# A change to a kernel

A Trainium2 kernel in Tile for eight cores. Each change is traced through the code before it is run; then its result is given, and at the end why.

## The inputs

From the reference program:

~~~python
D_MODEL = 1024
BATCH = 1
SEQ = 512
DEPTH = 1
CHUNK = 64
EPS = 1e-6
POOL_WINDOWS = (2, 4, 8, 16)
POOL_WIDTH = D_MODEL
POOL_GROUP = POOL_WIDTH // len(POOL_WINDOWS)
LRU_WIDTH = D_MODEL
LRU_BLOCKS = 16
LRU_BLOCK = LRU_WIDTH // LRU_BLOCKS
CONV_WIDTH = 4
LRU_C = 8.0
SB_HEADS = 8
SB_HEAD_DIM = 128
SB_WIDTH = SB_HEADS * SB_HEAD_DIM
Q_BLOCK = 128
N_BRANCH = 3
IN_COLS = POOL_WIDTH + LRU_WIDTH + 3 * SB_WIDTH + N_BRANCH * D_MODEL
D_FF = ((8 * D_MODEL + 3 * 256 - 1) // (3 * 256)) * 256
kernel_name = "hybrid_pool_rglru_stickbreak_block"
_drawn_inputs = setup_float32
def setup_float32(seed: int = 0) -> dict:
    key = jax.random.key(0)
    ks = jax.random.split(key, 24)
    f32 = jnp.float32
    nrm = lambda k, shape, s: jax.random.normal(k, shape, f32) * s
    u = jax.random.uniform(ks[13], (DEPTH, LRU_WIDTH), f32, minval=0.9, maxval=0.999)
    p = u ** (1.0 / LRU_C)
    lru_lambda = jnp.log(p) - jnp.log1p(-p)
    return {
        "x": nrm(ks[0], (BATCH, SEQ, D_MODEL), 1.0),
        "norm_mix": 1.0 + nrm(ks[1], (DEPTH, D_MODEL), 0.02),
        "w_in": nrm(ks[2], (DEPTH, D_MODEL, IN_COLS), D_MODEL ** -0.5),
        "b_gate": nrm(ks[3], (DEPTH, N_BRANCH * D_MODEL), 0.01),
        "w_pool": nrm(ks[4], (DEPTH, len(POOL_WINDOWS), POOL_GROUP, POOL_GROUP), POOL_GROUP ** -0.5),
        "pool_scale": 1.0 + nrm(ks[5], (DEPTH, POOL_WIDTH), 0.1),
        "conv_w": nrm(ks[6], (DEPTH, CONV_WIDTH, LRU_WIDTH), CONV_WIDTH ** -0.5),
        "conv_b": nrm(ks[7], (DEPTH, LRU_WIDTH), 0.01),
        "w_rg": nrm(ks[8], (DEPTH, LRU_BLOCKS, LRU_BLOCK, LRU_BLOCK), LRU_BLOCK ** -0.5),
        "b_rg": nrm(ks[9], (DEPTH, LRU_WIDTH), 0.01),
        "w_ig": nrm(ks[10], (DEPTH, LRU_BLOCKS, LRU_BLOCK, LRU_BLOCK), LRU_BLOCK ** -0.5),
        "b_ig": nrm(ks[11], (DEPTH, LRU_WIDTH), 0.01),
        "lru_lambda": lru_lambda,
        "q_norm": 1.0 + nrm(ks[14], (DEPTH, SB_HEAD_DIM), 0.02),
        "k_norm": 1.0 + nrm(ks[15], (DEPTH, SB_HEAD_DIM), 0.02),
        "w_branch": nrm(ks[16], (DEPTH, N_BRANCH, D_MODEL, D_MODEL), D_MODEL ** -0.5),
        "w_out": nrm(ks[17], (DEPTH, D_MODEL, D_MODEL), D_MODEL ** -0.5),
        "norm_ffn": 1.0 + nrm(ks[18], (DEPTH, D_MODEL), 0.02),
        "w_ffn_gate": nrm(ks[19], (DEPTH, D_MODEL, D_FF), D_MODEL ** -0.5),
        "w_ffn_up": nrm(ks[20], (DEPTH, D_MODEL, D_FF), D_MODEL ** -0.5),
        "w_ffn_down": nrm(ks[21], (DEPTH, D_FF, D_MODEL), D_FF ** -0.5),
    }
def setup_float32(seed=0):
    import zlib
    import numpy as np
    out = dict(_drawn_inputs(seed))
    spreads = {}
    factors = {'norm_mix': 3.849,
     'b_gate': 8.0,
     'b_rg': 56.405,
     'b_ig': 48.043,
     'q_norm': 8.0,
     'k_norm': 8.0,
     'norm_ffn': 4.571,
     'conv_b': 6.204}
    for name, (base, spread) in spreads.items():
        noise = np.random.default_rng([zlib.crc32(name.encode()), seed]).standard_normal(out[name].shape)
        drawn = base * np.exp(spread * noise) if base else spread * noise
        out[name] = __import__('jax').numpy.asarray(drawn.astype(out[name].dtype))
    for name, factor in factors.items():
        out[name] = (out[name] * factor).astype(out[name].dtype)
    return out
def setup_inputs():
    return {k: jnp.asarray(v).astype(jnp.bfloat16) for k, v in setup_float32(0).items()}
~~~

## The kernel

This version passes the check below.

~~~python
import numpy as np
import ml_dtypes
import concourse.bass as bass
from concourse import mybir
BF = mybir.dt.bfloat16
F32 = mybir.dt.float32
ACT = mybir.ActivationFunctionType
OP = mybir.AluOpType
ALL8 = ("core_a", "core_b", "hbm")
def input_shard_spec():
    return {
        "w_branch": (None, None, None, ALL8),
        "conv_w": (None, None, ALL8),
        "conv_b": (None, ALL8),
        "w_rg": (None, ALL8, None, None),
        "w_ig": (None, ALL8, None, None),
        "b_rg": (None, ALL8),
        "b_ig": (None, ALL8),
        "lru_lambda": (None, ALL8),
        "w_out": (None, None, ALL8),
        "norm_ffn": (None, ALL8),
        "w_ffn_gate": (None, None, ALL8),
        "w_ffn_up": (None, None, ALL8),
        "w_ffn_down": (None, None, ALL8),
    }
def _constants():
    ident = np.eye(128, dtype=np.float32)
    q = np.arange(128)
    mask = np.where(q[None, :] >= q[:, None], 1e30, 0.0).astype(np.float32)
    bands = np.zeros((4, 128, 272), np.float32)
    tp = np.arange(128)[:, None]
    t = np.arange(128)[None, :]
    for g, w in enumerate((2, 4, 8, 16)):
        inwin = (tp <= t) & (tp > t - w)
        bands[g, :, 0:128] = np.where(inwin, 1.0 / np.minimum(t + 1, w), 0.0) - (tp == t)
        bands[g, :, 128:256] = np.where(inwin, 1.0 / w, 0.0) - (tp == t)
        bands[g, :, 256:272] = np.where(tp - 128 > t[:, :16] - w, 1.0 / w, 0.0)
    c = np.concatenate([ident, mask], axis=1)
    return c.astype(ml_dtypes.bfloat16), bands.astype(ml_dtypes.bfloat16)
def kernel(tc, ins, outs):
    nc = tc.nc
    out = outs[0]
    x = ins["x"]
    w_in = ins["w_in"]
    PE, DVE, SC, GP, SP = nc.tensor, nc.vector, nc.scalar, nc.gpsimd, nc.sync
    cst_np, bands_np = _constants()
    cst_d = nc.inline_tensor(cst_np, name="cst_im")
    bands_d = nc.inline_tensor(bands_np, name="cst_bands")
    ET = mybir.EngineType
    order = tc.manual_schedule(engines={ET.PE, ET.Activation, ET.DVE, ET.Pool, ET.SP})
    with order, tc.sbuf_pool(name="sb", bufs=1) as sb, tc.sbuf_pool(name="wk", bufs=2) as wk, tc.psum_pool(name="ps", bufs=8) as pp:
        def psum(shape, dtype=F32):
            return pp.tile(shape, dtype, name="ps", tag="ps")
        eps = sb.tile([128, 3], F32, name="eps")
        DVE.memset(eps[:, 0:1], 1e-6)
        DVE.memset(eps[:, 1:2], 128e-6)
        DVE.memset(eps[:, 2:3], 1.0)
        zero = sb.tile([128, 512], BF, name="zero", tag="zero")
        DVE.memset(zero[:], 0.0)
        xt = [sb.tile([128, 1024], BF, name=f"xt{t}", tag=f"xt{t}") for t in range(4)]
        lamc = sb.tile([128, 1], BF, name="lamc")
        cst = sb.tile([128, 256], BF, name="cst")
        ident = cst[:, 0:128]
        cmask = cst[:, 128:256]
        vA = sb.tile([8, 128], BF, name="vA")
        dmy = sb.tile([128, 4], F32, name="dmy")
        def load_x(e, t):
            e.dma_start(out=xt[t][:], in_=x[0, t * 128:(t + 1) * 128, :])
        load_x(SP, 0)
        SC.dma_start(out=lamc[:], in_=ins["lru_lambda"][0].rearrange("(p o) -> p o", o=1))
        GP.dma_start(out=cst[:], in_=cst_d[:, :])
        load_x(SC, 2)
        load_x(SP, 1)
        load_x(SP, 3)
        SC.activation(dmy[:, 0:1], eps[:, 0:1], ACT.Softplus)
        GP.dma_start(out=vA[:], in_=ins["norm_mix"][0].rearrange("(k p) -> k p", p=128))
        vB = sb.tile([10, 128], BF, name="vB")
        GP.dma_start(out=vB[0:4, :], in_=ins["conv_w"][0])
        GP.dma_start(out=vB[4:5, :], in_=ins["conv_b"][:, :])
        GP.dma_start(out=vB[5:6, :], in_=ins["b_rg"][:, :])
        GP.dma_start(out=vB[6:7, :], in_=ins["b_ig"][:, :])
        pid = SP.partition_id()
        w4 = sb.tile([128, 8, 4, 128], BF, name="w4", tag="w4")
        wl = sb.tile([128, 8, 128], BF, name="wl")
        wgt = sb.tile([128, 3, 8, 128], BF, name="wgt")
        def load_cols(dst, c0):
            SP.dma_start(out=dst, in_=w_in[0, :, bass.ds(pid * 128 + c0, 128)].rearrange("(k p) c -> p k c", p=128))
        SP.dma_start(out=vB[7:10, :], in_=ins["b_gate"][0].rearrange("(b c) -> b c", b=3)[:, bass.ds(pid * 128, 128)])
        for i in range(2):
            SP.dma_start(out=w4[:, 4 * i:4 * i + 4, 1, :],
                         in_=w_in[0, 512 * i:512 * i + 512, bass.ds(pid * 128 + 3072, 128)].rearrange("(k p) c -> p k c", p=128))
        load_cols(w4[:, :, 0, :], 2048)
        load_cols(wl[:], 1024)
        load_cols(w4[:, :, 3, :], 0)
        load_cols(w4[:, :, 2, :], 4096)
        gq2 = sb.tile([128, 2], BF, name="gq2")
        gnf = sb.tile([128, 1], F32, name="gnf")
        nfc = sb.tile([128, 1], BF, name="nfc")
        vC = sb.tile([4, 256], BF, name="vC")
        for i, n in enumerate(("q_norm", "k_norm")):
            GP.dma_start(out=gq2[:, i:i + 1], in_=ins[n][0].rearrange("(p o) -> p o", o=1))
        wrc = sb.tile([128, 2, 64], BF, name="wrc")
        GP.dma_start(out=wrc[:, 0, :], in_=ins["w_rg"][0].rearrange("h i j -> (h i) j"))
        GP.dma_start(out=wrc[:, 1, :], in_=ins["w_ig"][0].rearrange("h i j -> (h i) j"))
        GP.dma_start(out=vC[:], in_=ins["pool_scale"][0].rearrange("(g j) -> g j", g=4))
        GP.dma_start(out=nfc[:], in_=ins["norm_ffn"][0].rearrange("(p o) -> p o", o=1))
        band = sb.tile([128, 272], BF, name="band")
        SP.dma_start(out=band[:], in_=bands_d[bass.ds(pid // 2, 1), :, :].rearrange("o p c -> p (o c)"))
        wpl = sb.tile([128, 8, 256], BF, name="wpl")
        SP.dma_start(out=wpl[:], in_=ins["w_pool"][0].rearrange("g (ii p) j -> p (g ii) j", p=128))
        for b in (2, 0, 1):
            load_cols(wgt[:, b, :, :], 5120 + 1024 * b)
        wb = [sb.tile([128, 8, 128], BF, name=f"wb{b}") for b in range(3)]
        SP.dma_start(out=wb[2][:], in_=ins["w_branch"][0, 2].rearrange("(p k) c -> p k c", k=8))
        SP.dma_start(out=wb[0][:].rearrange("p (g h) c -> p g (h c)", h=2),
                     in_=ins["w_branch"][0, 0].rearrange("(g p h) c -> p g (h c)", g=4, h=2))
        SP.dma_start(out=wb[1][:], in_=ins["w_branch"][0, 1].rearrange("(p k) c -> p k c", k=8))
        wo = sb.tile([128, 8, 128], BF, name="wo")
        wfg = sb.tile([128, 8, 384], BF, name="wfg")
        wfu = sb.tile([128, 8, 352], BF, name="wfu")
        wfd = sb.tile([128, 22, 128], BF, name="wfd", tag="w4")
        def load_wfg(i, e=GP):
            ks = (slice(0, 4), slice(4, 8))[i]
            e.dma_start(out=wfg[:, ks, 0:352], in_=ins["w_ffn_gate"][0].rearrange("(p k) c -> p k c", k=8)[:, ks, :])
        def load_wfu(i, e):
            e.dma_start(out=wfu[:, 4 * i:4 * i + 4, :],
                        in_=ins["w_ffn_up"][0].rearrange("(p k) c -> p k c", k=8)[:, 4 * i:4 * i + 4, :])
        def load_ffn_down():
            rows = ins["w_ffn_down"][0].rearrange("(R f) c -> R f c", R=8)
            for j in range(3):
                nb = 8 if j < 2 else 6
                GP.dma_start(out=wfd[:, 8 * j:8 * j + nb, :].rearrange("p b c -> p (b c)"),
                             in_=rows[:, 128 * j:128 * j + 16 * nb, :].rearrange("R (a b) c -> R a (b c)", b=nb))
        onesq = sb.tile([128, 128], BF, name="onesq")
        DVE.memset(onesq[:], 1.0)
        onesc = onesq[:, 0:1]
        c4 = sb.tile([128, 2], F32, name="c4")
        sp = sb.tile([128, 1], F32, name="sp")
        SC.activation(sp[:], lamc[:], ACT.Softplus, scale=-1.0)
        SC.activation(dmy[:, 1:2], eps[:, 0:1], ACT.Abs_reciprocal_sqrt)
        pw = psum([128, 512])
        for i in range(7):
            PE.matmul(pw[:], zero[:, 0:128], zero[:], start=True, stop=True)
        ss = sb.tile([128, 4], F32, name="ss")
        rstd = sb.tile([128, 4], F32, name="rstd")
        rsb = sb.tile([128, 4], BF, name="rsb")
        epf = sb.tile([128, 4], F32, name="epf")
        epb = sb.tile([128, 4], BF, name="epb")
        R = sb.tile([128, 512], BF, name="R")
        gA = sb.tile([128, 8], F32, name="gA")
        gqk = sb.tile([128, 1], F32, name="gqk")
        wri = sb.tile([128, 2, 128], BF, name="wri")
        ul = sb.tile([128, 516], BF, name="ul")
        Pt = [sb.tile([128, 128 * (i + 1) + 1], F32, name=f"P{i}") for i in range(4)]
        hT = sb.tile([128, 8, 512], BF, name="hT", tag="hT")
        def tsl(t):
            return slice(t * 128, (t + 1) * 128)
        def sumsq(t):
            junk = wk.tile([128, 1024], BF, name="junk", tag="th")
            if t % 2 == 1:
                SC.activation(junk[:], xt[t][:], ACT.Square, accum_out=ss[:, t:t + 1])
            else:
                DVE.scalar_tensor_tensor(junk[:], xt[t][:], 1.0, xt[t][:], OP.mult, OP.mult, accum_out=ss[:, t:t + 1])
        def ht_mm(h, q):
            pt = psum([128, 2, 256])
            for j in range(2):
                for t in (2 * h, 2 * h + 1):
                    PE.matmul(pt[:, j, tsl(t - 2 * h)], xt[t][:, tsl(2 * q + j)], ident, start=True, stop=True)
            return pt
        def ht_ev(h, q, pt, act):
            hs = slice(h * 256, (h + 1) * 256)
            if act:
                for j in range(2):
                    k = q * 2 + j
                    SC.activation(hT[:, k, hs], pt[:, j, :], ACT.Copy, scale=gA[:, k:k + 1])
            else:
                DVE.tensor_tensor(hT[:, 2 * q:2 * q + 2, hs], pt[:], gA[:, 2 * q:2 * q + 2].unsqueeze(2).broadcast_to([128, 2, 256]), OP.mult)
        def eps_cols(h):
            c = slice(2 * h, 2 * h + 2)
            DVE.tensor_scalar(epf[:, c], ss[:, c], 128e-6 / 1024, 128e-12, OP.mult, OP.add)
            DVE.tensor_copy(epb[:, c], epf[:, c])
        sumsq(0)
        sumsq(1)
        pA = psum([128, 8], BF)
        PE.transpose(pA[:], vA[:], ident[0:8, 0:8])
        DVE.tensor_copy(gA[:], pA[:])
        p0 = [ht_mm(0, q) for q in range(4)]
        for q in range(4):
            ht_ev(0, q, p0[q], q % 2 == 1)
        p1 = [ht_mm(1, q) for q in range(4)]
        xeT = sb.tile([128, 512], BF, name="xeT")
        xe = sb.tile([128, 4, 128], BF, name="xe", tag="zero")
        for q in range(4):
            ht_ev(1, q, p1[q], q == 1)
        sumsq(3)
        eps_cols(0)
        sumsq(2)
        DVE.tensor_scalar(c4[:, 0:1], sp[:], 4.0, None, OP.mult)
        DVE.scalar_tensor_tensor(gqk[:], gq2[:, 0:1], -1.0, gq2[:, 1:2], OP.mult, OP.mult)
        vec = sb.tile([128, 10], F32, name="vec")
        cdg = sb.tile([128, 4, 128], BF, name="cdg")
        GP.memset(ul[:, 0:4], 0.0)
        GP.memset(wri[:], 0.0)
        pid_gp = GP.partition_id()
        for t in range(4):
            GP.tensor_copy(xe[:, t, :], xt[t][:, bass.ds(pid_gp * 128, 128)])
        for j in range(2):
            for h in range(2):
                GP.tensor_copy(wri[h * 64:(h + 1) * 64, j, h * 64:(h + 1) * 64], wrc[h * 64:(h + 1) * 64, j, :])
        for i in range(4):
            GP.memset(Pt[i][:, 128 * (i + 1):128 * (i + 1) + 1], 1.0)
        def hsl(h):
            return slice(h * 256, (h + 1) * 256)
        def lru_consts():
            pB = psum([128, 10], BF)
            PE.transpose(pB[:], vB[:], ident[0:10, 0:10])
            DVE.tensor_copy(vec[:], pB[:])
        def conv_consts():
            for j in range(4):
                DVE.tensor_scalar(cdg[:, j, :], ident, vec[:, j:j + 1], None, OP.mult)
        def proj_half(p, w_, h, ks=range(8)):
            for k in ks:
                PE.matmul(p, w_[k], hT[:, k, hsl(h)], start=(k == 0), stop=(k == 7))
        xc = sb.tile([128, 512], BF, name="xc")
        trg = sb.tile([128, 2, 512], F32, name="trg", tag="trg")
        la = sb.tile([128, 512], F32, name="la", tag="xt0")
        dd = sb.tile([128, 512], F32, name="dd", tag="xt1")
        lw = sb.tile([128, 512], F32, name="lw", tag="xt2")
        lb = sb.tile([128, 512], F32, name="lb", tag="xt3")
        rsm = sb.tile([128, 512], F32, name="rsm")
        ylru = sb.tile([128, 512], BF, name="ylru")
        wl_ = [wl[:, k, :] for k in range(8)]
        wq_ = [w4[:, k, 0, :] for k in range(8)]
        wk_ = [w4[:, k, 1, :] for k in range(8)]
        qkT = sb.tile([128, 2, 512], BF, name="qkT")
        sqk = sb.tile([128, 2, 512], BF, name="sqk")
        rk = sb.tile([128, 512], F32, name="rk")
        rq = sb.tile([128, 4], F32, name="rq")
        uT = sb.tile([128, 4, 128], BF, name="uT")
        vT = sb.tile([128, 4, 128], BF, name="vT")
        tiny = sb.tile([128, 1], F32, name="tiny")
        GP.memset(tiny[:], 1e-24)
        GP.tensor_copy(gnf[:], nfc[:])
        def tok_proj(p_, t, c):
            for k in range(8):
                PE.matmul(p_, hT[:, k, tsl(t)], w4[:, k, c, :], start=(k == 0), stop=(k == 7))
        wms = {}
        zs = {}
        def att_z(i):
            n = (i + 1) * 128
            z = psum([128, 512])
            PE.matmul(z[:, 0:n], qkT[:, 0, tsl(i)], qkT[:, 1, 0:n], start=True, stop=i > 1)
            if i < 2:
                PE.matmul(z[:, i * 128:n], ident, cmask, start=False, stop=True)
            zs[i] = z
        keeps = {}
        def att_s(i):
            n = (i + 1) * 128
            keeps[i] = keep = sb.tile([128, 512], F32, name=f"keep{i}")
            SC.activation(keep[:, 0:n], zs[i][:, 0:n], ACT.Sigmoid, scale=rq[:, i:i + 1])
            if i > 1:
                GP.affine_select(keep[:, i * 128:n], keep[:, i * 128:n], [[-1, 128]], OP.is_gt, 1.0, base=0, channel_multiplier=1)
        def att_w(i, hook=None):
            n = (i + 1) * 128
            keep = keeps[i]
            P = Pt[i]
            DVE.tensor_tensor_scan(P[:, 0:n][:, ::-1], keep[:, 0:n][:, ::-1], keep[:, 0:n][:, ::-1], 1.0, OP.mult, OP.bypass)
            if hook:
                hook()
            w = sb.tile([128, n], BF, name=f"w{i}")
            DVE.tensor_tensor(w[:, 0:n], P[:, 1:n + 1], P[:, 0:n], OP.subtract)
            wms[i] = w
        wTs = {}
        pws = {}
        def att_tr(i):
            n = (i + 1) * 128
            pw = psum([128, 512], BF)
            for j in range(i + 1):
                PE.transpose(pw[:, tsl(j)], wms[i][:, tsl(j)], ident)
            pws[i] = pw
        def att_tev(i, eng=SC):
            n = (i + 1) * 128
            wTs[i] = sb.tile([128, 512], BF, name=f"wT{i}")
            if eng is SC:
                SC.copy(wTs[i][:, 0:n], pws[i][:, 0:n])
            else:
                DVE.tensor_copy(wTs[i][:, 0:n], pws[i][:, 0:n])
        ysb = sb.tile([128, 512], BF, name="ysb")
        def att_av(i):
            po = psum([128, 128])
            for j in range(i + 1):
                PE.matmul(po[:], vT[:, j, :], wTs[i][:, tsl(j)], start=(j == 0), stop=(j == i))
            DVE.tensor_copy(ysb[:, tsl(i)], po[:])
        hold = sb.tile([1, 4], BF, name="hold")
        pT_pool = sb.tile([128, 512], BF, name="pTpool")
        def pool_mean():
            pb = psum([128, 512])
            for t in range(4):
                o = t * 128
                PE.matmul(pb[:, o:o + 128], uT[:, t, :], band[:, 0:128] if t == 0 else band[:, 128:256], start=True, stop=(t == 0))
                if t > 0:
                    PE.matmul(pb[:, o:o + 16], uT[:, t - 1, :], band[:, 256:272], start=False, stop=True)
            return pb
        tg = [sb.tile([128, 512], F32, name=f"tg{b}") for b in range(3)]
        pgs = {}
        def gate(b, h):
            gate_mm(b, h)
            gate_ev(b, h)
        def gate_mm(b, h, ks=range(8)):
            if ks[0] == 0:
                pgs[(b, h)] = psum([128, 256])
            pg = pgs[(b, h)]
            for k in ks:
                PE.matmul(pg[:], wgt[:, b, k, :], hT[:, k, hsl(h)], start=(k == 0), stop=(k == 7))
        def gate_ev(b, h):
            DVE.tensor_tensor(tg[b][:, hsl(h)], pgs[(b, h)][:], R[:, hsl(h)], OP.mult)
            SC.activation(tg[b][:, hsl(h)], tg[b][:, hsl(h)], ACT.Sigmoid, bias=vec[:, 7 + b:8 + b])
        vcc = sb.tile([128, 8], F32, name="vcc")
        yp = sb.tile([128, 2, 8, 32], BF, name="yp")
        def scale_c():
            pC = psum([128, 8], BF)
            for h in range(2):
                PE.transpose(pC[:, 4 * h:4 * h + 4], vC[:, h::2], ident[0:4, 0:4])
            DVE.tensor_copy(vcc[:].rearrange("p (g h) -> p h g", h=2), pC[:].rearrange("p (h g) -> p h g", h=2))
        def pool_mm():
            py = psum([128, 8, 64])
            for h in range(2):
                for g in range(4):
                    for ii in range(2):
                        PE.matmul(py[:, 2 * g + h, :], wpl[:, 2 * g + ii, h::2], epl[:, 2 * g + ii, :], start=(ii == 0), stop=(ii == 1))
            return py
        def pool_ev(py, h):
            DVE.tensor_tensor(yp[:, h], py[:, :, 32 * h:32 * h + 32], vcc[:].unsqueeze(2).broadcast_to([128, 8, 32]), OP.mult)
        def pool_send(h):
            return bcast(ev0[h][:], yp[:, h].rearrange("p m t -> p (m t)"), "R p f -> S p R f")
        epl = sb.tile([128, 8, 64], BF, name="epl")
        ev0 = [sb.tile([128, 8, 256], BF, name=f"ev0{h}") for h in range(2)]
        ev = [None] + [sb.tile([128, 8, 512], BF, name=f"ev{b}") for b in (1, 2)]
        em = [sb.tile([128, 8, 256], BF, name=f"em{h}") for h in range(2)]
        ex = [sb.tile([128, 8, 256], BF, name=f"ex{h}") for h in range(2)]
        es = [sb.tile([128, 256], BF, name=f"es{h}") for h in range(2)]
        ea = [[sb.tile([128, 8 if j < 2 else 6, 256], BF, name=f"ea{h}{j}") for j in range(3)] for h in range(2)]
        ef = [sb.tile([128, 8, 128], BF, name=f"ef{t}") for t in range(4)]
        shared = [epl[:]] + [e[:] for e in ev0 + ev[1:]] + [e[:] for e in em + ex + es] + [e[:] for hh in ea for e in hh] + [e[:] for e in ef]
        NS = 7 + 9 + 6 + 4
        with tc.collective(replica_groups=[list(range(8))], shared_outs=shared, sems=NS) as cc:
            sems = list(cc.sems)
            def bcast(dst, src, pat, mode="repeat", **sizes):
                s = sems.pop(0)
                inc = cc.remote_dma_broadcast_einops(dst, src, remote_sem=s, sizes=sizes or None, **{mode: pat})
                return dst, s, inc
            def arrive(b):
                dst, s, inc = b
                cc.wait_inc(s, inc, acquire=[dst])
            SPLIT = "R (a b) f -> S (R a) b f"
            pk = [None, None]
            pq = [None, None]
            pl = [None, None]
            pc = [None, None]
            pss = [None, None]
            def proj(lst, w_, h):
                lst[h] = psum([128, 256])
                proj_half(lst[h][:], w_, h)
            def k_ss(h):
                pss[h] = psum([128, 256])
                for i in range(2):
                    PE.matmul(pss[h][:, tsl(i)], epb[:, 2 * h + i:2 * h + i + 1].broadcast_to([128, 128]), ident, start=True, stop=False)
                    PE.matmul(pss[h][:, tsl(i)], onesq[:], sqk[:, 1, tsl(2 * h + i)], start=False, stop=True)
            def q_ss(h):
                psq = psum([128, 2])
                for i in range(2):
                    PE.matmul(psq[:, i:i + 1], sqk[:, 0, tsl(2 * h + i)], onesc, start=True, stop=True)
                for i in range(2):
                    SC.activation(rq[:, 2 * h + i:2 * h + i + 1], psq[:, i:i + 1], ACT.Abs_reciprocal_sqrt, bias=epf[:, 2 * h + i:2 * h + i + 1])
            def k_r(h):
                SC.activation(rk[:, hsl(h)], pss[h][:], ACT.Abs_reciprocal_sqrt, scale=1.0 / 128)
                DVE.tensor_tensor(qkT[:, 1, hsl(h)], pk[h][:], rk[:, hsl(h)], OP.mult)
            def q_ev(h):
                SC.activation(sqk[:, 0, hsl(h)], pq[h][:], ACT.Square)
                DVE.tensor_scalar(qkT[:, 0, hsl(h)], pq[h][:], gqk[:], None, OP.mult)
            def conv(h):
                pc[h] = psum([128, 256])
                for j in range(4):
                    PE.matmul(pc[h][:], cdg[:, j, :], ul[:, 1 + j + 256 * h:257 + j + 256 * h], start=(j == 0), stop=(j == 3))
                SC.activation(xc[:, hsl(h)], pc[h][:], ACT.Identity, bias=vec[:, 4:5])
            lru_consts()
            proj(pk, wk_, 0)
            SC.activation(sqk[:, 1, hsl(0)], pk[0][:], ACT.Square)
            proj(pk, wk_, 1)
            px = psum([128, 512], BF)
            for t in range(4):
                PE.transpose(px[:, tsl(t)], xe[:, t, :], ident)
            SC.activation(sqk[:, 1, hsl(1)], pk[1][:], ACT.Square)
            eps_cols(1)
            SC.activation(rstd[:], ss[:], ACT.Abs_reciprocal_sqrt, bias=eps[:, 0:1], scale=1.0 / 1024)
            DVE.tensor_copy(rsb[:], rstd[:])
            proj(pq, wq_, 0)
            k_ss(0)
            k_ss(1)
            pR = psum([128, 512])
            for t in range(4):
                PE.matmul(pR[:, tsl(t)], rsb[:, t:t + 1].broadcast_to([128, 128]), ident, start=True, stop=True)
            q_ev(0)
            k_r(0)
            k_r(1)
            DVE.tensor_copy(R[:], pR[:])
            DVE.tensor_copy(xeT[:], px[:])
            q_ss(0)
            proj(pq, wq_, 1)
            q_ev(1)
            conv_consts()
            def ri_mm(h):
                for j in range(2):
                    PE.matmul(pr[h][:, j, :], wri[:, j, :], xc[:, hsl(h)], start=True, stop=True)
            def lru_r(h):
                SC.activation(trg[:, 0, hsl(h)], pr[h][:, 0, :], ACT.Sigmoid, bias=vec[:, 5:6])
            def lru_i(h):
                SC.activation(trg[:, 1, hsl(h)], pr[h][:, 1, :], ACT.Sigmoid, bias=vec[:, 6:7])
            def lru_w(h):
                SC.activation(lw[:, hsl(h)], trg[:, 0, hsl(h)], ACT.Tanh, scale=c4[:, 0:1])
            def lru_in(h):
                s = hsl(h)
                GP.tensor_tensor(lb[:, s], trg[:, 1, s], xc[:, s], OP.mult)
                GP.tensor_tensor(lb[:, s], lb[:, s], lw[:, s], OP.mult)
            def lru_e(h):
                SC.activation(dd[:, hsl(h)], lw[:, hsl(h)], ACT.Abs_reciprocal_sqrt, bias=eps[:, 2:3])
            def lru_rsm(h):
                SC.activation(rsm[:, hsl(h)], lw[:, hsl(h)], ACT.Abs_reciprocal_sqrt, scale=0.25, bias=tiny[:])
                GP.tensor_tensor(lb[:, hsl(h)], lb[:, hsl(h)], rsm[:, hsl(h)], OP.mult)
            def lru_u(h):
                s = hsl(h)
                if h == 0:
                    DVE.tensor_tensor(dd[:, s], dd[:, s], dd[:, s], OP.mult)
                else:
                    SC.activation(dd[:, s], dd[:, s], ACT.Square)
                (DVE, GP)[h].tensor_tensor(lw[:, s], dd[:, s], lw[:, s], OP.mult)
            def lru_a(h):
                SC.activation(la[:, hsl(h)], lw[:, hsl(h)], ACT.Identity, scale=-2.0, bias=eps[:, 2:3])
            def lru_scan(h):
                s = hsl(h)
                DVE.tensor_tensor(lb[:, s], lb[:, s], dd[:, s], OP.mult)
                DVE.tensor_tensor_scan(ylru[:, s], la[:, s], lb[:, s], 0.0 if h == 0 else ylru[:, 255:256], OP.mult, OP.add)
            pr = [None, None]
            def ri(h):
                pr[h] = psum([128, 2, 256])
                ri_mm(h)
            def ul_ev(h):
                DVE.tensor_tensor(ul[:, 4 + 256 * h:260 + 256 * h], pl[h][:], R[:, hsl(h)], OP.mult)
            pl[0] = psum([128, 256])
            proj_half(pl[0][:], wl_, 0, range(5))
            q_ss(1)
            proj_half(pl[0][:], wl_, 0, range(5, 8))
            ul_ev(0)
            SC.activation(dmy[:, 3:4], eps[:, 0:1], ACT.Sigmoid)
            att_z(0)
            pl[1] = psum([128, 256])
            proj_half(pl[1][:], wl_, 1, range(4))
            att_z(1)
            proj_half(pl[1][:], wl_, 1, range(4, 8))
            ul_ev(1)
            att_s(0)
            att_s(1)
            conv(0)
            att_z(3)
            att_z(2)
            att_w(0)
            att_w(1)
            att_s(3)
            conv(1)
            SP.dma_start(out=hold[:, 0:2], in_=xc[0:1, 256:258])
            SP.dma_start(out=wo[:], in_=ins["w_out"][0].rearrange("(p k) c -> p k c", k=8))
            ri(0)
            lru_r(0)
            lru_w(0)
            pu = [psum([128, 2, 128]) for h in range(2)]
            tok_proj(pu[0][:, 0, :], 0, 3)
            att_w(3)
            att_s(2)
            ri(1)
            lru_r(1)
            scale_c()
            tok_proj(pu[0][:, 1, :], 1, 3)
            tok_proj(pu[1][:, 0, :], 2, 3)
            lru_i(0)
            tok_proj(pu[1][:, 1, :], 3, 3)
            lru_w(1)
            for t in range(2):
                SC.activation(uT[:, t, :], pu[0][:, t, :], ACT.Copy, scale=rstd[:, t:t + 1])
            lru_i(1)
            DVE.tensor_tensor(uT[:, 2:4, :], pu[1][:], rstd[:, 2:4].unsqueeze(2).broadcast_to([128, 2, 128]), OP.mult)
            lru_in(0)
            pv = [psum([128, 2, 128]) for h in range(2)]
            tok_proj(pv[0][:, 0, :], 0, 2)
            tok_proj(pv[0][:, 1, :], 1, 2)
            pb = pool_mean()
            att_tr(0)
            att_tr(1)
            DVE.tensor_copy(pT_pool[:].rearrange("p (s h t) -> p h s t", s=8, h=2), pb[:].rearrange("p (h s t) -> p h s t", h=2, s=8))
            SP.dma_start(out=hold[:, 2:4], in_=pT_pool[0:1, 0:2])
            load_wfg(0, SP)
            b_p = bcast(epl[:], pT_pool[:].rearrange("p (s t) -> p s t", s=8), "R p S t -> S p R t", mode="rearrange")
            lru_in(1)
            SC.activation(dmy[:, 1:2], eps[:, 0:1], ACT.Abs_reciprocal_sqrt)
            DVE.tensor_tensor(vT[:, 0:2, :], pv[0][:], rstd[:, 0:2].unsqueeze(2).broadcast_to([128, 2, 128]), OP.mult)
            att_tev(0, DVE)
            att_tev(1, DVE)
            tok_proj(pv[1][:, 0, :], 2, 2)
            att_tr(3)
            def av01():
                att_av(0)
                att_av(1)
            att_w(2, av01)
            b_sb0 = bcast(ev[2][:, :, 0:256], ysb[:, 0:256], SPLIT, a=16)
            tok_proj(pv[1][:, 1, :], 3, 2)
            lru_e(0)
            lru_e(1)
            lru_rsm(0)
            lru_rsm(1)
            lru_u(0)
            for t in (2, 3):
                SC.activation(vT[:, t, :], pv[1][:, t - 2, :], ACT.Copy, scale=rstd[:, t:t + 1])
            att_tev(3)
            lru_a(0)
            gate_mm(2, 0, range(5))
            arrive(b_p)
            py = pool_mm()
            pool_ev(py, 0)
            b_pool = [pool_send(0), None]
            att_tr(2)
            lru_u(1)
            att_tev(2)
            lru_a(1)
            SC.activation(dmy[:, 3:4], eps[:, 0:1], ACT.Sigmoid)
            lru_scan(0)
            b_lru = [bcast(ev[1][:, :, 0:256], ylru[:, 0:256], SPLIT, a=16), None]
            gate_mm(2, 0, range(5, 8))
            gate_mm(0, 0)
            lru_scan(1)
            b_lru[1] = bcast(ev[1][:, :, 256:512], ylru[:, 256:512], SPLIT, a=16)
            gate_ev(2, 0)
            gate_ev(0, 0)
            pool_ev(py, 1)
            gate_mm(1, 0, range(4))
            att_av(2)
            att_av(3)
            b_sb1 = bcast(ev[2][:, :, 256:512], ysb[:, 256:512], SPLIT, a=16)
            gate_mm(1, 0, range(4, 8))
            gate_ev(1, 0)
            mg = [sb.tile([128, 256], BF, name=f"mg{h}") for h in range(2)]
            def qsl(q):
                return slice(q * 128, (q + 1) * 128)
            def branch_q():
                acc = wk.tile([128, 256], F32, name="acc", tag="acc")
                for n, b in enumerate((2, 0)):
                    pbr = psum([128, 256])
                    for k in range(8):
                        if b == 0:
                            mv, o = ev0[0][:, :, k * 32:(k + 1) * 32], pbr[:].rearrange("p (r t) -> p r t", t=32)
                        else:
                            mv, o = ev[b][:, k, hsl(0)], pbr[:]
                        PE.matmul(o, wb[b][:, k, :], mv, start=(k == 0), stop=(k == 7))
                    if n == 0:
                        DVE.tensor_tensor(acc[:], tg[b][:, hsl(0)], pbr[:], OP.mult)
                    else:
                        tmp = wk.tile([128, 256], F32, name="tmp", tag="tmp")
                        DVE.tensor_tensor(tmp[:], tg[b][:, hsl(0)], pbr[:], OP.mult)
                        DVE.tensor_tensor(acc[:], acc[:], tmp[:], OP.add)
                arrive(b_lru[0])
                res = []
                for q in range(2):
                    pbr = psum([128, 128])
                    for k in range(8):
                        PE.matmul(pbr[:], wb[1][:, k, :], ev[1][:, k, qsl(q)], start=(k == 0), stop=(k == 7))
                    tmp = wk.tile([128, 128], F32, name="tmpq")
                    DVE.tensor_tensor(tmp[:], tg[1][:, qsl(q)], pbr[:], OP.mult)
                    DVE.tensor_tensor(mg[0][:, qsl(q)], acc[:, qsl(q)], tmp[:], OP.add)
                    res.append(bcast(em[0][:, :, qsl(q)], mg[0][:, qsl(q)], SPLIT, a=16))
                return res
            def out_q(h, q):
                po = psum([128, 128])
                for k in range(8):
                    PE.matmul(po[:], wo[:, k, :], em[h][:, k, qsl(q)], start=(k == 0), stop=(k == 7))
                DVE.tensor_tensor(x2[h][:, qsl(q)], po[:], xeT[:, tsl(2 * h + q)], OP.add)
                DVE.tensor_scalar(x2g[h][:, qsl(q)], x2[h][:, qsl(q)], gnf[:], None, OP.mult)
                r = bcast(ex[h][:, :, qsl(q)], x2g[h][:, qsl(q)], SPLIT, a=16)
                if q == 0:
                    sqx[h] = wk.tile([128, 256], BF, name="sq")
                SC.activation(sqx[h][:, qsl(q)], x2[h][:, qsl(q)], ACT.Square)
                return r
            def ffn_q(h, q, j, u):
                if q == 0:
                    fp[(h, j, u)] = psum([128, 256])
                p_ = fp[(h, j, u)]
                for k in range(8):
                    PE.matmul(p_[:, qsl(q)], (wfg, wfu)[u][:, k, tsl(j)], ex[h][:, k, qsl(q)], start=(k == 0), stop=(k == 7))
            def branch(h):
                acc = wk.tile([128, 256], F32, name="acc", tag="acc")
                for n, b in enumerate((2, 0, 1)):
                    pbr = psum([128, 256])
                    for k in range(8):
                        if b == 0:
                            mv, o = ev0[h][:, :, k * 32:(k + 1) * 32], pbr[:].rearrange("p (r t) -> p r t", t=32)
                        else:
                            mv, o = ev[b][:, k, hsl(h)], pbr[:]
                        PE.matmul(o, wb[b][:, k, :], mv, start=(k == 0), stop=(k == 7))
                    if n == 0:
                        DVE.tensor_tensor(acc[:], tg[b][:, hsl(h)], pbr[:], OP.mult)
                        b_es[0] = out_ssq(0)
                        load_wfu(1, GP)
                    else:
                        tmp = wk.tile([128, 256], F32, name="tmp", tag="tmp")
                        DVE.tensor_tensor(tmp[:], tg[b][:, hsl(h)], pbr[:], OP.mult)
                        DVE.tensor_tensor(acc[:] if n == 1 else mg[h][:], acc[:], tmp[:], OP.add)
                return bcast(em[h][:], mg[h][:], SPLIT, a=16)
            x2 = [sb.tile([128, 256], F32, name=f"x2{h}") for h in range(2)]
            xhi = [sb.tile([128, 256], BF, name=f"xhi{h}") for h in range(2)]
            x2g = [sb.tile([128, 256], BF, name=f"x2g{h}") for h in range(2)]
            sqs = [sb.tile([16, 256], BF, name=f"sqs{h}") for h in range(2)]
            rB = [sb.tile([128, 256], F32, name=f"rB{h}") for h in range(2)]
            sqx = {}
            def out_ssq(h):
                pq = psum([128, 256])
                PE.matmul(pq[:], onesq[:], sqx[h][:], start=True, stop=True)
                DVE.tensor_copy(sqs[h][:], pq[0:16, :])
                return bcast(es[h][:], sqs[h][:], "R p f -> S (R p) f")
            def make_xhi(h):
                DVE.tensor_copy(xhi[h][:], x2[h][:])
            def ffn_norm(h):
                pr = psum([128, 256])
                PE.matmul(pr[:], onesq[:], es[h][:], start=True, stop=True)
                SC.activation(rB[h][:], pr[:], ACT.Abs_reciprocal_sqrt, scale=1.0 / 16384, bias=eps[:, 0:1])
            fp = {}
            def ffn_mm(h, j, u):
                w_ = wfu if u else wfg
                if u and j == 2:
                    p_ = psum([128, 128])
                    for k in range(8):
                        for q in range(2):
                            PE.matmul(p_[64 * q:64 * q + 64, :], wfu[:, k, 256:320], ex[h][:, k, qsl(q)], start=(k == 0), stop=(k == 7))
                else:
                    p_ = psum([128, 256])
                    for k in range(8):
                        PE.matmul(p_[:], w_[:, k, tsl(j)], ex[h][:, k, :], start=(k == 0), stop=(k == 7))
                fp[(h, j, u)] = p_
            def wfg_tail():
                SC.copy(wfg[:, :, 352:384], wfu[:, :, 320:352])
            ut2 = [sb.tile([96, 256], F32, name=f"ut2{h}") for h in range(2)]
            gts = [sb.tile([128, 256], F32, name=f"gt{j}") for j in range(3)]
            def ffn_gate(h, j):
                m = 128 if j < 2 else 96
                gt = gts[j]
                DVE.tensor_tensor(gt[0:m, :], fp[(h, j, 0)][0:m, :], rB[h][0:m, :], OP.mult)
                SC.activation(gt[0:m, :], gt[0:m, :], ACT.Silu)
                if j == 2:
                    DVE.tensor_tensor(ut2[h][64:96, :], fp[(h, 2, 0)][96:128, :], rB[h][64:96, :], OP.mult)
            def ffn_act(h, j):
                m = 128 if j < 2 else 96
                if j < 2:
                    ut = wk.tile([128, 256], F32, name="ut", tag="tmp")
                    DVE.tensor_tensor(ut[:], fp[(h, j, 1)][:], rB[h][:], OP.mult)
                else:
                    ut = ut2[h]
                    for q in range(2):
                        DVE.tensor_tensor(ut[0:64, qsl(q)], fp[(h, 2, 1)][64 * q:64 * q + 64, :], rB[h][0:64, qsl(q)], OP.mult)
                av = sb.tile([128, 256], BF, name=f"av{h}{j}")
                DVE.tensor_tensor(av[0:m, :], gts[j][0:m, :], ut[0:m, :], OP.mult)
                return bcast(ea[h][j][:], av[0:m, :], SPLIT, a=16)
            pf = {}
            def down_mm(t, js, first, last):
                h, tl = t // 2, tsl(t % 2)
                if first:
                    pf[t] = psum([128, 128])
                    PE.matmul(pf[t][:], xhi[h][:, tl], ident, start=True, stop=False)
                for j in js:
                    nb = 8 if j < 2 else 6
                    for b in range(nb):
                        PE.matmul(pf[t][:], ea[h][j][:, b, tl], wfd[:, 8 * j + b, :], start=False, stop=(last and j == js[-1] and b == nb - 1))
            def finish(t):
                fin = sb.tile([128, 128], BF, name=f"fin{t}")
                SC.copy(fin[:], pf[t][:])
                r = bcast(ef[t][:], fin[:], "R p e -> S p R e")
                arrive(r)
                for u, p in {0: ((0, slice(0, 128)),), 1: (), 2: ((1, slice(0, 64)), (2, slice(0, 128)), (1, slice(64, 128))), 3: ((3, slice(0, 128)),)}[t]:
                    SP.dma_start(out=out[0, u * 128 + p.start:u * 128 + p.stop, :].rearrange("p (r e) -> p r e", r=8), in_=ef[u][p])
            arrive(b_sb0)
            arrive(b_pool[0])
            b_em0 = branch_q()
            b_pool[1] = pool_send(1)
            load_wfg(1)
            gate(0, 1)
            gate(1, 1)
            gate_mm(2, 1, range(4))
            b_es = {}
            b_ex0 = []
            for q in range(2):
                arrive(b_em0[q])
                b_ex0.append(out_q(0, q))
            load_wfu(0, GP)
            gate_mm(2, 1, range(4, 8))
            gate_ev(2, 1)
            SC.activation(dmy[:, 2:3], eps[:, 0:1], ACT.Abs_reciprocal_sqrt)
            arrive(b_sb1)
            arrive(b_pool[1])
            arrive(b_lru[1])
            b_em1 = branch(1)
            load_ffn_down()
            make_xhi(0)
            arrive(b_ex0[0])
            ffn_q(0, 0, 0, 0)
            ffn_q(0, 0, 1, 0)
            arrive(b_ex0[1])
            ffn_q(0, 1, 0, 0)
            arrive(b_es[0])
            ffn_norm(0)
            wfg_tail()
            SC.activation(dmy[:, 0:1], eps[:, 0:1], ACT.Silu)
            ffn_q(0, 1, 1, 0)
            ffn_gate(0, 0)
            ffn_gate(0, 1)
            ffn_mm(0, 0, 1)
            arrive(b_em1)
            b_ex1 = [out_q(1, q) for q in range(2)]
            ffn_mm(0, 2, 0)
            b_es1 = out_ssq(1)
            ffn_gate(0, 2)
            SC.activation(dmy[:, 0:1], eps[:, 0:1], ACT.Abs_reciprocal_sqrt)
            b_a00 = ffn_act(0, 0)
            ffn_mm(0, 1, 1)
            b_a01 = ffn_act(0, 1)
            ffn_mm(0, 2, 1)
            b_a02 = ffn_act(0, 2)
            make_xhi(1)
            arrive(b_ex1[0])
            ffn_q(1, 0, 0, 0)
            ffn_q(1, 0, 0, 1)
            arrive(b_ex1[1])
            ffn_q(1, 1, 0, 0)
            arrive(b_es1)
            ffn_norm(1)
            SC.activation(dmy[:, 0:1], eps[:, 0:1], ACT.Silu)
            ffn_gate(1, 0)
            ffn_q(1, 1, 0, 1)
            b_a1 = [ffn_act(1, 0)]
            for j in range(1, 3):
                ffn_mm(1, j, 0)
                ffn_gate(1, j)
                ffn_mm(1, j, 1)
                b_a1.append(ffn_act(1, j))
            b_a10, b_a11, b_a12 = b_a1
            arrive(b_a00)
            arrive(b_a01)
            arrive(b_a02)
            down_mm(0, (0, 1, 2), True, True)
            finish(0)
            down_mm(1, (0, 1, 2), True, True)
            finish(1)
            arrive(b_a10)
            arrive(b_a11)
            down_mm(2, (0, 1), True, False)
            arrive(b_a12)
            down_mm(2, (2,), False, True)
            finish(2)
            down_mm(3, (0, 1, 2), True, True)
            finish(3)
~~~

## The check

Each version is built for the chip and then run in the instruction-level simulator with its race detector on. The run must end, and the outputs must be finite and agree with the reference within bounds. A version can fail by a data race, a semaphore race, a deadlock, NaN or inf, wrong values, a read of memory that it has not written, or a refusal by the build. The simulator fills memory that was never written with NaN and refuses most reads of bytes that still belong to an earlier tile. Tile gives a tile its slot at its first write; tiles of one tag take their slots in the order in which the code first writes them, while other ready work may be reordered; a deadlock over slots is found when the kernel is built.

## Change 1, to the kernel above

~~~diff
--- before.py
+++ after.py
@@ -291,7 +291,8 @@
             for j in range(i + 1):
                 PE.matmul(po[:], vT[:, j, :], wTs[i][:, tsl(j)], start=(j == 0), stop=(j == i))
             DVE.tensor_copy(ysb[:, tsl(i)], po[:])
-        hold = sb.tile([1, 4], BF, name="hold")
+        hold = sb.tile([1, 2], BF, name="hold")
+        hold2 = sb.tile([1, 2], F32, name="hold2")
         pT_pool = sb.tile([128, 512], BF, name="pTpool")
         def pool_mean():
             pb = psum([128, 512])
@@ -487,6 +488,8 @@
             for t in range(2):
                 SC.activation(uT[:, t, :], pu[0][:, t, :], ACT.Copy, scale=rstd[:, t:t + 1])
             lru_i(1)
+            SP.dma_start(out=hold2[:], in_=trg[0:1, 1, 510:512])
+            load_wfg(0, SP)
             DVE.tensor_tensor(uT[:, 2:4, :], pu[1][:], rstd[:, 2:4].unsqueeze(2).broadcast_to([128, 2, 128]), OP.mult)
             lru_in(0)
             pv = [psum([128, 2, 128]) for h in range(2)]
@@ -496,8 +499,6 @@
             att_tr(0)
             att_tr(1)
             DVE.tensor_copy(pT_pool[:].rearrange("p (s h t) -> p h s t", s=8, h=2), pb[:].rearrange("p (h s t) -> p h s t", h=2, s=8))
-            SP.dma_start(out=hold[:, 2:4], in_=pT_pool[0:1, 0:2])
-            load_wfg(0, SP)
             b_p = bcast(epl[:], pT_pool[:].rearrange("p (s t) -> p s t", s=8), "R p S t -> S p R t", mode="rearrange")
             lru_in(1)
             SC.activation(dmy[:, 1:2], eps[:, 0:1], ACT.Abs_reciprocal_sqrt)
~~~

### Trace

1. The diff, hunk by hunk.
 - Hunk 1: `hold` shrinks from [1, 4] to [1, 2] BF; a new tile `hold2` [1, 2] F32 is added to pool `sb`, bufs=1, with its own default tag.
 - Hunk 2: after `lru_i(1)`, two SP instructions are added: a DMA of `trg[0:1, 1, 510:512]` into `hold2[:]`, then `load_wfg(0, SP)`, which writes `wfg[:, 0:4, 0:352]`.
 - Hunk 3: after the `pT_pool` copy, the DMA `hold[:, 2:4]` from `pT_pool` and `load_wfg(0, SP)` are removed.

2. Remaining uses of `hold`. The first is `SP.dma_start(out=hold[:, 0:2], in_=xc[0:1, 256:258])`: columns 0 and 1 of a two-column tile, in bounds. The only line that used columns 2:4 is removed. Nothing reads `hold`. Closed.

3. Shape and dtype of the new DMA. `trg` is [128, 2, 512] F32; `trg[0:1, 1, 510:512]` has an integer middle index, so it is [1, 2] F32, bytes 4088 to 4096 of the partition row. `hold2[:]` is [1, 2] F32. There is no cast, so the Trainium skill's rule that a casting DMA needs GpSimd is not touched; SP may issue it. Each side is 8 bytes and F32-aligned. The same skill's HWDGE text lets a transfer use fewer than 16 engines, with the sequencer supplying the rest of the count, so a tiny transfer still completes.

4. Who writes `trg[0, 1, 510:512]` before the read? `lru_i(1)` is `SC.activation(trg[:, 1, hsl(1)], pr[1][:, 1, :], ACT.Sigmoid, ...)`, with hsl(1) = 256:512. It covers 510 and 511 and stands directly before the DMA in the code. Tile records a read after a write from ScalarE to the SP DMA, so a semaphore orders them.

5. Does anything overwrite those bytes later? `trg` carries tag "trg", used by no other tile. The row 1 half is written only by `lru_i`, called once per h. `lru_in` reads `trg[:, 1, s]` on GpSimd; two readers do not conflict. `lru_w` reads plane 0. No write follows the DMA. Closed.

6. `hold2` storage. Its first write is this DMA, into its own slot. Removing two bf16 columns and adding two floats: a row of 8 bytes becomes 4 plus 8, each padded. With padding, the growth is at most one padded unit, 32 bytes per partition. Is the total near the limit? The large items in KiB: xt 8, w4/wfd 8, wl 2, wgt 6, wpl 4, wb 6, wo 2, wfg 6, wfu 5.5, Pt about 5, hT 8, trg 4, keep 8, w and wT about 6.5, tg 6, ev0 8, ev 16, em 8, ex 8, ea 22, ef 8, epl 1, cdg and q/k/u/v tiles about 9, rest about 30, wk about 10. That is near 205 on a rough count, against about 208 usable, so bytes matter.

7. Sum in bytes. Startup: xt 8192, cst 512, zero/xe 1024, w4/wfd 8192, wl 2048, wgt 6144, wrc 256, vC 512, band 544, wpl 4096, wb 6144, wo 2048, wfg 6144, wfu 5632, onesq 256, R 1024, wri 512, ul 1032, Pt 5136, hT 8192, vA and vB 512: 68152. Middle: xeT 1024, cdg 1024, xc 1024, trg 4096, rsm 2048, ylru 1024, qkT 2048, sqk 2048, rk 2048, uT 1024, vT 1024, keep 8192, w 2560, wT 4096, ysb 1024, pT_pool 1024, tg 6144, yp 1024: 42496. Exchange: epl 1024, ev0 8192, ev 16384, em 8192, ex 8192, es 1024, ea 22528, ef 8192: 73728. Tail: mg 1024, x2 2048, xhi 1024, x2g 1024, sqs 1024, rB 2048, ut2 2048, gts 3072, av 3072, fin 1024: 17408. `wk`, two slots: th 4096, acc 2048, tmp 2048, tmpq 1024, sq 1024: 10240. Small tiles about 800. Total about 212800 against 212992 for 208 KiB.

8. That correction puts the sum within a few hundred bytes of the limit. Small tiles at 32 bytes each: eps, lamc, dmy, gq2, gnf, nfc, c4, sp, ss, rstd, rsb, epf, epb, gA, gqk, vec (64), tiny, vcc, hold: 19 names, 640 bytes. The sum is 212664, leaving 328; `hold2` takes 32, so it fits.

9. `load_wfg(0, SP)` earlier. `wfg` has its own tag, so no slot is awaited. Its other writers, `load_wfg(1)` and `wfg_tail()`, touch planes 4:8 and columns 352:384. Every reader comes later in `ffn_q`.

10. Cycle on SP: the queue waits for `lru_i(1)`, which needs `pr[1]` and `vec`; neither depends on a later SP instruction, as `wo` is issued earlier and `w_out` is not read there. No cycle.

11. Forecast: a pass. The riskiest access is the `hold2` DMA from `trg`, closed by the `lru_i(1)` line before it; the space margin is the residual doubt.

Verdict before the run: it passes the check (chance of passing: 90 in 100).

### Result

The version was refused by the build.

~~~text
ValueError: Not enough space for pool "wk" with 10 kb per partition, max_allocated=0 in MemoryType.SB. There was 9.96875 kb per partition left
Pool allocated at kernel.py:59
~~~

## Trying a fix

The message says that `wk` needs 10 KiB per partition, 10240 bytes, and that 9.96875 KiB, 10208 bytes, are left: 32 too few. `wk` is unchanged: two slots each of 2048, 1024, 1024, 512 and 512 bytes. In `sb`, `hold` keeps one padded 32-byte unit at four or at two bf16 columns, so shrinking it frees nothing. The new line `hold2 = sb.tile([1, 2], F32, name="hold2")` adds one unit, exactly the shortfall. Step 8's 328 spare bytes did not exist: it left `Pt` and `ul` unpadded, 136 bytes, and the message shows the remainder taken as well. A repair can hold the two floats without another unit. `dmy` is scratch of the right dtype: six columns are 24 bytes, within its unit, and columns 4:6 are unused.

~~~diff
--- before.py
+++ after.py
@@ -64,5 +64,5 @@
         cmask = cst[:, 128:256]
         vA = sb.tile([8, 128], BF, name="vA")
-        dmy = sb.tile([128, 4], F32, name="dmy")
+        dmy = sb.tile([128, 6], F32, name="dmy")
         def load_x(e, t):
             e.dma_start(out=xt[t][:], in_=x[0, t * 128:(t + 1) * 128, :])
@@ -293,5 +293,4 @@
             DVE.tensor_copy(ysb[:, tsl(i)], po[:])
         hold = sb.tile([1, 2], BF, name="hold")
-        hold2 = sb.tile([1, 2], F32, name="hold2")
         pT_pool = sb.tile([128, 512], BF, name="pTpool")
         def pool_mean():
@@ -489,5 +488,5 @@
                 SC.activation(uT[:, t, :], pu[0][:, t, :], ACT.Copy, scale=rstd[:, t:t + 1])
             lru_i(1)
-            SP.dma_start(out=hold2[:], in_=trg[0:1, 1, 510:512])
+            SP.dma_start(out=dmy[0:1, 4:6], in_=trg[0:1, 1, 510:512])
             load_wfg(0, SP)
             DVE.tensor_tensor(uT[:, 2:4, :], pu[1][:], rstd[:, 2:4].unsqueeze(2).broadcast_to([128, 2, 128]), OP.mult)
~~~

Without `hold2`, `sb` shrinks by 32 bytes, and `dmy` stays in its unit, so exactly 10240 bytes should remain for `wk`, as in the passing kernel. The DMA writes columns 4:6, which no activation touches and nothing reads; even a dependency kept per tile would only add a wait without a cycle. Both sides are F32, so SP casts nothing. The zero margin and the first real run of the earlier `load_wfg(0, SP)` are the remaining risks, both small. Chance of passing: 93 in 100.

The patched version passed the check.

The run confirms that the refusal is gone and that the earlier `load_wfg(0, SP)` passes; the patched version was not run on a chip. The patch cures the fault, giving up only the separate tile `hold2`; `wk` still has no room to grow.

## Why change 1 failed

The deciding rule is the builder's: a pool is placed only if its whole padded size fits in what the earlier pools leave, and one padded unit over is a refusal. Padding makes the eight bytes of `hold2` cost 32, which is the whole shortage in the message. Before the change, both small DMAs wrote into the one tile `hold`, within a single unit, and the kernel fitted with nothing to spare.

On a chip. The build refuses this version, so no program exists and nothing reaches a chip.

The trace in hindsight. Step 8 went wrong: "leaving 328; `hold2` takes 32, so it fits." It rests on step 7's unpadded sizes. `ul` is 1056 bytes padded, not 1032. The four `Pt` tiles are 544, 1056, 1568 and 2080, or 5248 rather than 5136. `rq` is missing from the small names, another 32 bytes. That adds 168, so the sum before the change is 212832 and the assumed slack is 160.

The step also took 212992 as an exact limit, while the Trainium skill's SBUF page gives only ≈208 KiB. The message's shortage implies a limit of 212832 on this count. The remaining 160 bytes are explained by no printed line. A sum this close could not support "so it fits".

Step 6 did state the growth of one 32-byte unit correctly, and step 2's check of `hold` holds. Step 9's "Every reader comes later in `ffn_q`" is incomplete: `ffn_mm` with `u` equal to 0 also reads `wfg`. Those calls come later too, so the step's conclusion stands, and the patched version ran with that load in its earlier place. The trace named no second fault, and the run showed none.

To carry over. When a change adds even a tiny SBUF tile to a nearly full kernel, sum every slot at the size of its tag's largest tile, rounded up to a multiple of 32 bytes, note that shrinking a tile inside one unit frees nothing, and do not treat an approximate capacity as exact to a few hundred bytes.
